# A change to a kernel

A Trainium2 kernel in Tile. Each change is traced through the code before it is run; then its result is given, and at the end why.

## The inputs

From the reference program:

~~~python
D_MODEL = 1024
BATCH = 1
SEQ = 512
DEPTH = 2
HEAD_DIM = 64
MIX_WIDTH = D_MODEL
A_HEADS = 4
DIFF_QK_DIM = HEAD_DIM // 2
DIFF_V_DIM = HEAD_DIM
B_HEADS = 6
C_HEADS = 6
DILATED_PATTERNS = ((128, 1), (512, 4), (2048, 16))
Q_BLOCK = 128
ROPE_THETA = 10000.0
D_FF = 2816
CONV_WIDTH = 3
NORM_EPS = 1e-6
SUBLN_EPS = 1e-5
FORGET_BIAS_INIT = 4.0
A_Q = A_HEADS * 2 * DIFF_QK_DIM
A_K = A_HEADS * 2 * DIFF_QK_DIM
A_V = A_HEADS * DIFF_V_DIM
B_W = B_HEADS * HEAD_DIM
C_W = C_HEADS * HEAD_DIM
IN_COLS = A_Q + A_K + A_V + 3 * B_W + 3 * C_W + C_HEADS
DEPTH_2 = 1
CHUNK = 64
N_MEM = 256
D_MIX = D_MODEL
D_RNN = D_MIX // 2
D_ATT = D_MIX - D_RNN
N_RNN_BLOCKS = 8
RNN_BLOCK = D_RNN // N_RNN_BLOCKS
CONV_WIDTH_2 = 4
RG_LRU_C = 8.0
N_ATT_HEADS = 8
ATT_HEAD_DIM = D_ATT // N_ATT_HEADS
LEFT_CHUNKS = 8
BAND = (LEFT_CHUNKS + 1) * CHUNK
REL_CLIP = 128
N_XHEADS = 4
XHEAD_DIM = D_MODEL // N_XHEADS
N_GROUPS = 4
EXPERTS_PER_GROUP = 8
N_EXPERTS = N_GROUPS * EXPERTS_PER_GROUP
def setup_inputs(seed=0):
    out = dict(first_inputs(seed))
    for name, value in second_inputs(seed + 1).items():
        if name != "x":
            out[name + "_2"] = value
    return out
def setup_inputs(seed=0):
    import zlib
    import numpy as np
    out = dict(_drawn_inputs(seed))
    spreads = {}
    factors = {'g_attn': 3.802,
     'subln_g': 3.404,
     'g_mlp': 3.593,
     'conv_b': 3.867,
     'rnn_ba_2': 8.0,
     'rnn_bx_2': 4.858,
     'gn_att_w_2': 3.18,
     'ln2_w_2': 8.0,
     'mem_norm_w_2': 8.0,
     'router_group_b_2': 64.0,
     'router_expert_b_2': 38.352,
     'final_norm_w_2': 7.772,
     'ln3_w_2': 8.0}
    for name, (base, spread) in spreads.items():
        noise = np.random.default_rng([zlib.crc32(name.encode()), seed]).standard_normal(out[name].shape)
        drawn = base * np.exp(spread * noise) if base else spread * noise
        out[name] = jnp.asarray(drawn.astype(out[name].dtype))
    for name, factor in factors.items():
        out[name] = (out[name] * factor).astype(out[name].dtype)
    return out
~~~

## The kernel

This version passes the check below. Parts that the changes do not touch are left out, as marked.

~~~python
import math
from contextlib import ExitStack, contextmanager, nullcontext
import numpy as np
import concourse.bass as bass
import concourse.tile as tile
from concourse import mybir
F32 = mybir.dt.float32
F32R = mybir.dt.float32r
I32 = mybir.dt.int32
AF = mybir.ActivationFunctionType
ALU = mybir.AluOpType
PSUM = bass.MemoryType.PSUM
P = 128
T = 512
D = 1024
KD = D // P
NT = T // P
DFF = 2816
KF = DFF // P
HF = KF // 2
# ... lines 21 to 35 left out
    at = [((j + 0.5) / len(l) + 0.2 * (n > 0), n, f) for n, l in enumerate(lists) for j, f in enumerate(l)]
# ... lines 37 to 62 left out
    def __init__(self, B, nk, dim, scale=None, n=T, pool=None):
        self.B, self.nk, self.dim, self.scale, self.n, self.r = B, nk, dim, scale, n, None
# ... lines 65 to 74 left out
        B = self.B
        n = (s.stop - s.start) // P
        ps = B.pst("sum")[:, :n]
# ... lines 78 to 89 left out
class Block:
    def __init__(self, tc, I, ctx):
        self.tc, self.nc, self.I = tc, tc.nc, I
# ... lines 93 to 95 left out
        self.ps = ctx.enter_context(tc.tile_pool(name="ps", bufs=1, space=PSUM))
# ... lines 97 to 100 left out
        self.wp = self.dense2.enter_context(self.pool("wp"))
# ... lines 102 to 127 left out
        raw = self.wp.tile([P, WCH], F32, tag="wr", name="wr", bufs=3)[:, :n]
        pool, nb = (self.wx, 3) if x else (self.wp, 3)
        hi = pool.tile([P, WCH], F32R, tag="wh", name="wh", bufs=nb)[:, :n]
# ... lines 131 to 144 left out
        mm(ps, wh, ah, start=first, stop=False)
        mm(ps, wh, al, start=False, stop=False)
        mm(ps, wl, ah, start=False, stop=last)
# ... lines 148 to 150 left out
        return self.ps.tile([P, T], F32, tag=tag, name=name, bufs=BANKS[tag])
# ... lines 152 to 163 left out
    def fm(self, ps, w, act, s=slice(0, T), ks=None):
# ... lines 165 to 168 left out
        ps = self.acc()
# ... lines 170 to 179 left out
    def residual(self, srcs, act, kt_n, gate, norms, tail=0, pre=lambda: None, after=None, begun=()):
        nc = self.nc
        def done(n, ps, s):
# ... lines 183 to 189 left out
            if after is not None:
                after(n)
        n0 = len(srcs) - tail
        for n, (ps, w) in enumerate(begun):
# ... lines 194 to 227 left out
        return [self.wchunk(src[kp], 4 * n, x) for kp in range(KD // 4)]
    def tt(self, name, n=T):
        return self.tmp.tile([P, T], F32, tag="t", name=name, bufs=5)[:, :n]
    def lnexp(self):
        self.nc.scalar.preload_act_table_set("natural_log_exp_and_others")
    def rsqrt(self, sums, dim, w, eps=None):
        nc = self.nc
        epst, epsv = (self.epsn, 1e-6) if eps is None else eps
        t = self.vec.tile([P, 4, w], F32, name="rs", tag=f"rs{w}", bufs=4)
        v, y, a, r = (t[:, i] for i in range(4))
        nc.scalar.activation(y, sums, AF.Ln, bias=epst, scale=1.0 / dim)
        nc.vector.tensor_scalar(v, sums, 1.0 / dim, epsv, op0=ALU.mult, op1=ALU.add)
        nc.scalar.activation(y, y, AF.Exp, scale=-0.5)
        nc.vector.scalar_tensor_tensor(a, y, -0.5, y, op0=ALU.mult, op1=ALU.mult)
        nc.vector.tensor_mul(a, a, v)
        nc.vector.scalar_tensor_tensor(r, a, 1.5, y, op0=ALU.add, op1=ALU.mult)
        return r
    def spread(self, r, name="R"):
        R = self.pst(name)
        for j in range(r.shape[1]):
            self.nc.tensor.transpose(R[:, j * P:(j + 1) * P], r[:, j:j + 1].to_broadcast([P, P]), self.ident)
        return R[:, :r.shape[1] * P]
    def hslot(self, k, n=T):
        return (self.hp.tile([P, T], F32R, tag=f"hh{k}", name="hh")[:, :n],
                self.hp.tile([P, T], F32R, tag=f"hl{k}", name="hl")[:, :n])
    def apply(self, k, x, s, R, gain, shift=None, slot=None, keep=None):
        nc = self.nc
        hh, hl = slot
        t = self.tt("hn", s.stop - s.start)
        nc.vector.scalar_tensor_tensor(t, x[:, s], gain[:, k:k + 1], R, op0=ALU.mult, op1=ALU.mult)
        if shift is None:
            nc.scalar.copy(hh[:, s], t)
            nc.vector.tensor_sub(hl[:, s], t, hh[:, s])
        else:
            nc.scalar.activation(hh[:, s], t, AF.Identity, bias=shift[:, k:k + 1])
            nc.vector.scalar_tensor_tensor(hl[:, s], t, shift[:, k:k + 1], hh[:, s], op0=ALU.add, op1=ALU.subtract)
        if keep is not None:
            keep(k, t, s)
    def gsplit(self, src, g, slot):
        nc = self.nc
        nc.scalar.activation(slot[0], src, AF.Identity, scale=g)
        nc.vector.scalar_tensor_tensor(slot[1], src, g, slot[0], op0=ALU.mult, op1=ALU.subtract)
    def spread_to(self, r, t):
        self.nc.scalar.copy(t, self.spread(r))
        return t
    def normed(self, norm, gain, shift=None, keep=None, ahead=AHEAD):
        slots = [self.hslot(k) for k in range(KD)]
        def act_of(hf):
            with self.tc.high_priority(offset=ahead):
                R = self.spread(norm.rstd(hf))
                for k in range(KD):
                    self.apply(k, self.x[k], HALF[hf], R, gain, shift, slots[k], keep)
            return slots
        return slots, act_of
    def mod_begin(self, layer):
        nc = self.nc
        mod = self.vec.tile([P, 48], F32, name="mod", tag="mod", bufs=2)
        bm = self.vec.tile([P, 48], F32, name="bm", tag="bm", bufs=2)
        nc.sync.dma_start(out=bm, in_=self.I["b_mod"][layer])
        return mod, bm
    def mod_part(self, layer, mod, bm, cols, pool=None):
        nc = self.nc
        for j in cols:
            if pool is None:
                w = self.wp.tile([P, WCH], F32, tag="wr", name="wm", bufs=3)[:, :D]
            else:
                w = pool.tile([P, D], F32, tag="wm", name="wm", bufs=4)
            nc.sync.dma_start(out=w, in_=self.I["w_mod"][layer, j])
            nc.vector.scalar_tensor_tensor(w, w, 1.0, self.scb, op0=ALU.mult, op1=ALU.mult, accum_out=mod[:, j:j + 1])
            nc.vector.tensor_add(mod[:, j:j + 1], mod[:, j:j + 1], bm[:, j:j + 1])
    def score(self, i, pairs, bias, st, m=0):
        nc = self.nc
        n = (i + 1) * P
        ps = self.bank("s", "s")[:, :n]
        q = slice(i * P, (i + 1) * P)
        for a, (qs, ks) in enumerate(pairs):
            nc.tensor.matmul(ps, qs[:, q], ks[:, :n], start=a == 0, stop=a == len(pairs) - 1)
        e = self.at.tile([P, n], F32, tag=f"e{i}", name="e", bufs=2)
        lo, den = st[:, m, 0, i:i + 1], st[:, m, 1, i:i + 1]
        nc.vector.tensor_tensor_reduce(out=e, in0=ps, in1=bias, scale=1.0, scalar=3e38,
                                       op0=ALU.add, op1=ALU.min, accum_out=lo)
        nc.scalar.activation(e, e, AF.Exp, bias=lo, scale=-1.0, accum_out=den)
        return e
    def head(self, pairs, bias_of, v_of, out, lam=None, after=None):
        nc = self.nc
        st = self.at.tile([P, 2, 2, NT], F32, tag="st", name="st", bufs=4)
        p, two = {}, []
        def s(i, m):
            e = self.score(i, pairs[m], bias_of(i), st, m)
            two.append(e)
            if m < len(pairs) - 1:
                return
            nc.vector.reciprocal(st[:, :len(pairs), 1, i], st[:, :len(pairs), 1, i])
            p[i] = two[0]
            if lam is not None:
                nc.vector.tensor_mul(st[:, 1, 1, i:i + 1], st[:, 1, 1, i:i + 1], lam)
                nc.scalar.mul(e, e, st[:, 1, 1, i:i + 1])
                nc.vector.scalar_tensor_tensor(p[i], p[i], st[:, 0, 1, i:i + 1], e, op0=ALU.mult, op1=ALU.subtract)
            else:
                if i == NT - 1:
                    nc.scalar.mul(e, e, st[:, 0, 1, i:i + 1])
# ... lines 329 to 335 stand in the diff
        groups = [(0,), (1, 3), (2,)]
        at, hl, po = {}, {}, []
        def turn(g):
            pt, c = self.pst(), 0
            for j in g:
                at[j] = c
                for i in range(j, NT):
                    nc.tensor.transpose(pt[:, c:c + P], p[i][:, j * P:(j + 1) * P], self.ident)
                    c += P
            ph = self.at.tile([P, T], F32R, tag="ph", name="ph", bufs=2)[:, :c]
            pl = self.at.tile([P, T], F32R, tag="pl", name="pl", bufs=2)[:, :c]
            self.split(pt[:, :c], ph, pl)
            hl[g] = (ph, pl)
        def product(g):
            if not po:
                po.append(self.bank("pv", "pv"))
            for h in hl[g]:
                for j in g:
                    n = (NT - j) * P
                    nc.tensor.matmul(po[0][:, j * P:], v_of(j), h[:, at[j]:at[j] + n], start=j == 0 and h is hl[g][0],
                                     stop=h is hl[g][1] and j == groups[-1][-1])
        def end():
            product(groups[2])
            t = self.tt("ot")[:64]
            nc.scalar.copy(t, po[0][64:128, :])
            nc.vector.tensor_add(out, po[0][0:64, :], t)
            if after is not None:
                after()
        def mid(a):
            turn(groups[a])
            product(groups[a - 1])
        return [lambda: turn(groups[0]), lambda: mid(1), lambda: mid(2), end]
    def tm_pieces(self, groups, ntt=NT):
        mm = self.nc.tensor.matmul
        todo, slow = [], []
        ws = None
        for gi, (src, n, act, each, end, more) in enumerate(groups):
            ws = ws if ws is not None else self.wtm(src, n)
            nws = None
            for tt in range(ntt):
                s = slice(tt * P, (tt + 1) * P)
                ps = self.acc()[:, :n]
                for k in range(KD):
                    wh, wl = ws[k // 4]
                    ah, al = act[k]
                    w = slice(k % 4 * n, (k % 4 + 1) * n)
                    mm(ps, ah[:, s], wh[:, w], start=k == 0, stop=False)
                    mm(ps, ah[:, s], wl[:, w], start=False, stop=False)
                    mm(ps, al[:, s], wh[:, w], start=False, stop=k == KD - 1)
                    if k == KD - 1:
                        each(tt, ps)
                    if k % 2:
                        yield True
                    if k % 2 and (tt > 0 or k > 4):
                        l = todo if todo and k in (1, 5) else slow
                        if l:
                            yield l.pop(0)() or True
                if tt == 1 and gi + 1 < len(groups):
                    nws = [self.wchunk(groups[gi + 1][0][0], 4 * groups[gi + 1][1])]
            if nws is not None:
                with self.tc.high_priority(offset=AHEAD):
                    nws.append(self.wchunk(groups[gi + 1][0][1], 4 * groups[gi + 1][1]))
            ws = nws
            todo += end()
            slow += more()
        todo += slow
        while todo:
            yield todo.pop(0)() or True
    def operands(self, qk, kind, qscale, out, mark, second=None):
        nc = self.nc
        d = 32 if kind == "A" else 64
        n = P // d
        op = lambda: self.at.tile([P, T], F32R, tag="op", name="op", bufs=self.nop)
        S = []
        def turned(a):
            pt = self.pst()
            for tt in range(NT):
                nc.tensor.transpose(pt[:, tt * P:(tt + 1) * P], qk[tt][:, a * P:(a + 1) * P], self.ident)
            return pt
        def queries():
# ... lines 416 to 454 left out
    def qk_copy(self, ps, r=None):
# ... lines 456 to 462 left out
        for tt, ps in enumerate(pss):
# ... lines 464 to 469 left out
def first_block(B, debug=None):
# ... lines 471 to 473 left out
    nc, I = B.nc, B.I
# ... lines 475 to 503 left out
        for j, ps in enumerate(B.linear_tm(I["xv_w"][c], mn, ntt=2)):
# ... lines 505 to 508 left out
def first_block_(B, const, debug):
    tc, nc, I = B.tc, B.nc, B.I
    B.scb = const.tile([P, D], F32, name="scb")
    B.epss = const.tile([P, 1], F32, name="epss")
# ... lines 513 to 550 left out
    B.strip = B.cload("strip", [P, T], const)
    B.bbias = B.cload("bbias", [P, T], const)
    B.ropeA = B.cload("ropeA", [P, NT, 2, 32], const)
    B.ropeB = B.cload("ropeB", [P, NT, 2, 64], const)
    B.ltri = B.cload("ltri1", [P, P], const)
    B.oneblk = B.cload("oneblk", [P, 2], const)
    wb = pro
    for layer in range(2):
# ... lines 559 to 567 left out
        nc.sync.dma_start(out=lp.rearrange("p a b -> p (a b)"), in_=bcast(I["lam"][layer], 128))
# ... lines 569 to 576 left out
        lam = lv[:, 2:3]
# ... lines 578 to 587 left out
        with B.pool("op") as op:
            o = [op.tile([P, T], F32, name=f"o{k}") for k in range(KD)]
            with B.pool("at") as at:
                B.at, B.nop = at, 14
                begun, oh = attention(B, layer, h, first, o, lam, sg, fb, late, I["w_out"][layer])
# ... lines 593 to 616 left out
        with B.pool("mlp") as mp:
            z = {}
            for f in range(KF):
# ... lines 620 to 628 left out
                                               op0=ALU.mult, op1=ALU.add)
                if f > 0:
                    pu = B.linear_fm(up[f], h, KD)
                last = nc.scalar.activation(y, y, AF.Silu)
                nc.vector.tensor_mul(y, y, pu)
                zh = mp.tile([P, T], F32R, tag=f"zh{f % HF}", name="zh")
                zl = mp.tile([P, T], F32R, tag=f"zl{f % HF}", name="zl")
                B.split(y, zh, zl)
                z[f % HF] = (zh, zl)
                if layer == 0:
                    late(1)
                    if f % 2 == 1:
                        B.mod_part(1, *mods[1], range(f // 2 * 48 // 11, (f // 2 + 1) * 48 // 11))
                down = [I["w_down"][layer, f // HF, n] for n in range(KD)]
                if f == HF - 1:
                    for n in range(KD):
                        ps = B.linear_fm(down[n], z, HF)
                        nc.vector.scalar_tensor_tensor(B.x[n], ps, mod[:, 40 + n:41 + n], B.x[n],
                                                       op0=ALU.mult, op1=ALU.add)
                elif f == KF - 1:
                    with tc.issue_after(last.ins):
                        B.lnexp()
                    if layer == 0:
                        got = B.residual(down, z, HF, mod[:, 40:48], nms, 1, lambda: B.wtm(I["w_qkv"][1, 0], x=True))
                    else:
                        h2 = [B.hslot(k) for k in range(KD)]
                        B.residual(down, z, HF, mod[:, 40:48], nms, after=None if debug is not None else
                                   lambda n: B.gsplit(B.x[n], gg[:, n:n + 1], h2[n]))
        nm = nms[0]
        if debug is not None and layer == debug[1] and debug[0] == "x":
            for k in range(KD):
                nc.sync.dma_start(out=I["dbg"][k], in_=B.x[k])
            wb.close()
            return
    return nms, gf, h2, wb
def log1p_exp_neg(nc, a, e, u):
    nc.scalar.activation(e, a, AF.Exp, scale=-1.0)
    nc.vector.tensor_scalar(u, e, 1.0, None, op0=ALU.add)
    nc.scalar.activation(a, u, AF.Ln)
    nc.vector.tensor_scalar(u, u, -1.0, None, op0=ALU.add)
    nc.vector.tensor_sub(u, e, u)
    nc.scalar.activation(e, a, AF.Exp, scale=-1.0)
    nc.vector.tensor_mul(u, u, e)
    nc.vector.tensor_add(a, a, u)
def attention(B, layer, h, first, o, lam, sg, fb, late, w_out):
    tc, nc, I, at = B.tc, B.nc, B.I, B.at
    w = I["w_qkv"][layer]
    B.acc_set(False)
    strip_of = lambda i: B.strip[:, T - (i + 1) * P:]
    bbias_of = lambda i: B.bbias[:, T - (i + 1) * P:]
    V, qk, QK, st = {}, {}, {}, {}
    fz = at.tile([P, NT, 6], F32, tag="fz", name="fz", bufs=1)
    def decayed(f, S, M2, S2):
        nc.gpsimd.tensor_copy(S2[:64], S[:64])
        nc.gpsimd.tensor_copy(S2[64:66], B.ones[64:66, :1].to_broadcast([2, T]))
        nc.scalar.copy(M2[64:66], st["f"][f // 4][32 * (f % 4):32 * (f % 4) + 2])
        return S2[:66], M2[:66]
    def unit(u):
        qk[u], QK[u] = [], []
        def each(tt, ps):
            if u < 5:
                cs, d = (B.ropeA, 32) if u < 2 else (B.ropeB, 64)
                qk[u].append(B.rope(ps[:, :256], d, cs[:, tt]))
            else:
                qk[u].append(B.qk_copy(ps))
            if u == FU:
                nc.vector.tensor_add(fz[:, tt], ps[:, 256:], fb)
        def end():
            return B.operands(qk[u], "A" if u < 2 else "B", -(32 ** -0.5) if u < 2 else -0.125, QK[u], f"q{u}",
                              (lambda j, *a: decayed(2 * u - 10 + j, *a)) if u >= 5 else None)
        src = I["w_c0"][layer] if u == FU else w[u - (u > FU)]
        return src, 262 if u == FU else 256, h, each, end, (lambda: forget_rows(B, fz, st)) if u == FU else list
    def values(c):
        def each(tt, ps):
            if tt == 0:
                V[c] = [at.tile([P, 4, 2, 64], F32R, tag=f"v{j}", name="v", bufs=2) for j in range(NT)]
            B.v_split([ps], V[c][tt:])
        return w[7 + c], 256, h, each, lambda: [lambda: f"v{c}"], list
    def head(hd):
        u, s = hd // 2, hd % 2
        v = lambda j: V[hd // 4][j][:, hd % 4]
        out = o[u][s * 64:(s + 1) * 64]
        if u < 2:
            return B.head(QK[u][2 * s:2 * s + 2], strip_of, v, out, lam)
        return B.head([QK[u][s]], bbias_of if u < 5 else strip_of, v, out)
    oh, begun = [], []
    def ends():
        def ready(k):
            oh.append(B.hslot(k))
            B.split(o[k], *oh[k])
        for k in range(6):
            ready(k)
        yield True
        for n in range(3):
            begun.append((B.acc() if n < 2 else B.bank("s", "s"), B.wtile(w_out[n], KD)))
            for k in range(6):
                B.fm(*begun[n], oh, ks=[k])
                yield True
            if n == 1:
                yield "o6"
                ready(6)
                for a in range(2):
                    B.fm(*begun[a], oh, ks=[6])
                    yield True
        B.fm(*begun[2], oh, ks=[6])
        yield True
    def pieces():
        yield from B.tm_pieces([unit(1), unit(2), values(1), unit(3), unit(4), values(2), unit(5), unit(6),
                                values(3), unit(7)])
        yield from ends()
    for tt, ps in enumerate(first):
        u0 = unit(0) if tt == 0 else u0
        u0[3](tt, ps)
    turns = u0[4]()
    v0 = values(0)
    for tt, ps in enumerate(B.linear_tm(v0[0], h)):
        v0[3](tt, ps)
        for f in turns[tt * len(turns) // NT:(tt + 1) * len(turns) // NT]:
            f()
    with tc.manual_schedule(engines={mybir.EngineType.PE}):
        fill = Filler(pieces(), 192)
        left, more = [], []
        for _ in range(LEAD):
            fill.step()
        for g in range(17):
            if g < 16:
                if g % 2 == 0 and g:
                    fill.upto(f"q{g // 2}")
                steps, rest = head(g)
            else:
                steps, rest = [], []
            if g % 4 == 1:
                fill.upto(f"v{g // 4}") if g > 1 else None
            mods = [lambda: late(1)] * MODS[g]
            fill.weave(interleave(steps, left, more, mods), sum(SHARE[:g + 1]) / sum(SHARE) if g < 14 else 1 + (g - 13) / 24)
            left = rest
            more = subln(B, o[g // 2 - 1], sg) if g in (2, 4) else []
        fill.rest()
    oh.append(B.hslot(7))
    B.split(o[7], *oh[7])
    return begun, oh
def subln(B, o, sg):
    nc = B.nc
    st = {}
    def sums():
        sq = B.tt("sq")
        nc.scalar.activation(sq, o, AF.Square)
        ps = B.pst("sum")[:, :2 * NT]
        for j in range(NT):
            nc.tensor.matmul(ps[:, 2 * j:2 * j + 2], sq[:, j * P:(j + 1) * P], B.oneblk, start=True, stop=True)
        r = B.rsqrt(ps, 64, 2 * NT, (B.epss, 1e-5))
        st["w"] = w = B.tt("rw")
        nc.vector.tensor_copy(w.rearrange("p (a d) -> p a d", d=64), r[:, :, None].to_broadcast([P, 2 * NT, 64]))
    def scale():
        w = st["w"]
        R = B.pst("R")
        for j in range(NT):
            nc.tensor.transpose(R[:, j * P:(j + 1) * P], w[:, j * P:(j + 1) * P], B.ident)
        nc.vector.scalar_tensor_tensor(o, o, sg, R, op0=ALU.mult, op1=ALU.mult)
    return [sums, scale]
def forget_rows(B, fz, st):
    nc, at = B.nc, B.at
    sm = lambda nm, dt=F32: at.tile([P, NT, 6], dt, tag=nm, name=nm, bufs=1)
    f2 = lambda t: t.rearrange("p a b -> p (a b)")
    hl, ts = [], {}
    out = st["f"] = []
    def logs():
        a, e, u = sm("fa"), sm("fe"), sm("fu")
# ... lines 797 to 804 left out
        ps = B.pst()[:, :NT * 6]
# ... lines 806 to 826 left out
def second_block_dense(B, first, h3, debug=None):
    tc, nc, I = B.tc, B.nc, B.I
# ... lines 829 to 831 left out
    with ExitStack() as xs:
# ... lines 833 to 856 left out
        for hd in range(4):
            es = []
            st = xa.tile([P, 2, NT], F32, tag="st", name="st", bufs=4)
            for i in range(NT):
                ps = B.bank("s", "s")[:, :256]
                s = slice(i * P, (i + 1) * P)
                for a in range(2):
                    k = 2 * hd + a
# ... lines 865 to 883 left out
            for n in range(2):
                ps = B.bank("pv", "pv")
                f = slice((2 * hd + n) * P, (2 * hd + n + 1) * P)
                for j in range(2):
                    B.mm3(ps, vm[j][0][:, f], vm[j][1][:, f], *pt2[j], j == 0, j == 1)
                oh.append(B.hslot(2 * hd + n))
# ... lines 890 to 892 left out
    B.residual([I["xo_w"][n] for n in range(KD)], oh, KD, None, [nm], after=h3())
    return nm
def mixer2(B, first):
    tc, nc, I = B.tc, B.nc, B.I
# ... lines 897 to 1015 left out
def chunk_attention(B, at, h, r12, gn, ya, nr, Rr, st):
    tc, nc, I = B.tc, B.nc, B.I
    w = I["w_qkv2"]
    V, qk, QK, Y = {}, {}, {}, {}
    def unit(u):
        qk[u], QK[u] = [], []
        return (w[u], 256, h, lambda tt, ps: qk[u].append(B.qk_copy(ps, r12[:, tt:tt + 1])),
                lambda: B.operands(qk[u], "B", -0.125, QK[u], f"q{u}"), list)
# ... lines 1024 to 1029 left out
    def head(hd):
        u, s = hd // 2, hd % 2
        if s == 0:
            Y[u] = at.tile([P, T], F32, tag="y", name="y", bufs=2)
        sb = at.tile([P, T], F32, tag="strip", name="strip", bufs=2)
        nc.sync.dma_start(out=sb, in_=I["rel"][hd])
        nc.vector.tensor_scalar(sb, sb, -1.0, None, op0=ALU.mult)
        nc.vector.memset(sb[0:64, T - 64:], BIG)
        def after():
            if u == 0:
                B.spread_to(nr.rstd(), Rr)
                st["na"] = Norm(B, 4, 512)
            st["na"].add(u, Y[u], slice(0, T))
            B.gsplit(Y[u], gn[:, 4 + u:5 + u], ya[u])
        return B.head([QK[u][s]], lambda i: sb[:, T - (i + 1) * P:],
                      lambda j: V[hd // 4][j][:, hd % 4], Y[u][s * 64:(s + 1) * 64], after=after if s else None)
    u0, v0 = unit(0), values(0)
    for tt, ps in enumerate(B.linear_tm(u0[0], h)):
        u0[3](tt, ps)
    turns = u0[4]()
    for tt, ps in enumerate(B.linear_tm(v0[0], h)):
# ... lines 1051 to 1053 left out
    with tc.manual_schedule(engines={mybir.EngineType.PE}):
        fill = Filler(B.tm_pieces([unit(1), unit(2), values(1), unit(3)]), 72)
        left = []
        for g in range(9):
            steps, rest = [], []
            if g < 8:
                if g % 2 == 0 and g:
                    fill.upto(f"q{g // 2}")
                steps, rest = head(g)
            if g == 5:
                fill.upto("v1")
            fill.weave(interleave(steps, left), (g + 1) / 6)
# ... lines 1066 to 1079 left out
        nc, I = B.nc, B.I
        self.B = B
        wr = mp.tile([P, KD, 36], F32, name="wrt")
        self.wh = mp.tile([P, KD, 36], F32R, name="wrh")
# ... lines 1084 to 1092 left out
        self.slot = mp.tile([P, 1], F32, name="slot")
# ... lines 1094 to 1119 left out
        B, nc, small, mp = self.B, self.B.nc, self.small, late
        self.late = late
        ps = self.ps
# ... lines 1123 to 1204 left out
class Experts:
    def __init__(self, B, er, hd, y2, nr, nh, nw=2):
        self.B, self.er0, self.er, self.hd, self.y2, self.nr, self.nh, self.nw = B, er, er, hd, y2, nr, nh, nw
# ... lines 1208 to 1212 left out
    def gather(self, i, ix):
        self.B.nc.gpsimd.indirect_dma_start(out=self.gx[i], out_offset=None, in_=self.hd[:, :],
# ... lines 1215 to 1219 left out
            return self.er0.tile([P, D], F32, tag="wr", name="ewr", bufs=self.nr)
        return self.er.tile([P, D], F32, tag="wr", name="ewr", bufs=self.nr1)
    def halves(self, raw):
        nc = self.B.nc
        hi = self.er.tile([P, D], F32R, tag="wh", name="ewh", bufs=self.nh)
# ... lines 1225 to 1233 left out
        self.B.nc.sync.dma_start(out=raw, in_=src)
        return self.halves(raw)
    def run(self, i, gu, dn, sidx, w, r, y=None, then=lambda: None):
        B, nc, wk = self.B, self.B.nc, self.wk
# ... lines 1238 to 1289 left out
def overflow(B, rt, ex, mp, hd, y2):
    tc, nc, I = B.tc, B.nc, B.I
# ... lines 1292 to 1296 left out
    with tc.If(rv > CAP):
        with tc.tile_pool(name="ov", bufs=1) as ov:
            one = Experts(B, ov, hd, y2, 1, 1, 1)
# ... lines 1300 to 1352 left out
def moe_block(B, dense, out):
    tc, nc, I = B.tc, B.nc, B.I
    with ExitStack() as cx:
        dr = cx.enter_context(tc.tile_pool(name="dr", bufs=1, space=bass.MemoryType.DRAM))
        hd = dr.tile([T, D], F32, name="hd")
# ... lines 1358 to 1361 left out
        def h3():
            st["ex"] = Experts(B, cx.enter_context(B.pool("er0", side="right")), hd, y2, NRAW, NH)
# ... lines 1364 to 1370 left out
            def after(n):
# ... lines 1372 to 1384 left out
                if n % 2:
                    c = slice((n - 1) * P, (n + 1) * P)
                    for d, t in ((hd, ht), (y2, xt)):
                        nc.gpsimd.dma_start(out=d.rearrange("(t p) d -> p t d", p=P)[:, :, c], in_=t)
            return after
# ... lines 1390 to 1393 left out
        with tc.high_priority(offset=AHEAD):
# ... lines 1395 to 1400 left out
        with tc.high_priority(offset=AHEAD):
# ... lines 1402 to 1404 left out
        overflow(B, rt, ex, late, hd, y2)
# ... lines 1406 to 1467 left out
def build(tc, I, out):
    with ExitStack() as ctx:
        dr = ctx.enter_context(tc.tile_pool(name="drm", bufs=1, space=bass.MemoryType.DRAM))
        B = Block(tc, I, ctx)
        B.kd = dr.tile([KD, P, 256], F32, name="kd")
        B.vd = dr.tile([2, P, D], F32, name="vd")
# ... lines 1474 to 1477 left out
        B.nc.sync.dma_start(out=B.I["dbg"][k], in_=B.x[k])
# ... lines 1479 to 1508 left out
def layout1(i):
# ... lines 1510 to 1523 left out
    A["lam"] = i["diff_lambda"].reshape(2, 1, 128)
# ... lines 1525 to 1578 left out
    wr = np.concatenate([g("router_group_w")[0], g("router_expert_w")[0].transpose(1, 0, 2).reshape(D, NE)], 1)
# ... lines 1580 to 1596 left out
    arrays, I = {}, {}
# ... lines 1598 to 1601 left out
        I[name] = nc.dram_tensor(f"in_{name}_dram", a.shape, F32, kind="ExternalInput").ap()
# ... lines 1603 to 1607 left out
~~~

## The check

Each version is built for the chip and then run in the instruction-level simulator with its race detector on. The run must end, and the outputs must be finite and agree with the reference within bounds. A version can fail by a data race, a semaphore race, a deadlock, NaN or inf, wrong values, a read of memory that it has not written, or a refusal by the build. The simulator fills memory that was never written with NaN and refuses most reads of bytes that still belong to an earlier tile. Tile gives a tile its slot at its first write; tiles of one tag take their slots in the order in which the code first writes them, while other ready work may be reordered; a deadlock over slots is found when the kernel is built.

## Change 1, to the kernel above

~~~diff
--- before.py
+++ after.py
@@ -329,7 +329,7 @@
                 else:
                     nc.vector.tensor_scalar(e, e, st[:, 0, 1, i:i + 1], None, op0=ALU.mult)
             two.clear()
-        steps = [lambda i=i, m=m: s(i, m) for i in range(NT) for m in range(len(pairs))]
+        steps = [lambda i=i, m=m: s(i, m) for i in reversed(range(NT)) for m in range(len(pairs))]
         return steps, self.pv(p, v_of, out, after)
     def pv(self, p, v_of, out, after):
         nc = self.nc
~~~

### Trace

1. The diff has one hunk, in `head`: the `steps` list now runs `i` as 3, 2, 1, 0 instead of 0, 1, 2, 3, with `m` still the inner loop. It touches the order of the score matmuls into PSUM tag `s`, the first writes of SBUF tags `e3` to `e0` (`bufs=2` each), the columns of `st`, and the filling of dictionary `p`. No shape or operand changes.

2. Do the values survive? `score` takes `q = slice(i * P, (i + 1) * P)`, `n = (i + 1) * P` and `bias_of(i)` from its own `i`. `two` collects one `i` at a time, because `m` is inner and `two.clear()` ends each group. For i=3, `two` holds e3(m0) and e3(m1), then clears; i=2 follows. `p[i] = two[0]` is keyed by `i`, and `i == NT - 1` tests the value rather than the position. Wrong values are closed by the per-`i` indexing.

3. Does `pv` read a `p[i]` before it is written? `rest` goes into `left = rest` and is woven in the next trip of `g`, after all steps of its own head. All four entries exist by then. Closed.

4. How long is each `e` slot held? For heads 0 to 3 (`u < 2`), `pairs` has two entries, so each `i` writes two tiles of `e{i}`, filling both slots. The m1 tile ends at `scalar_tensor_tensor(p[i], p[i], ..., e, ...)`. The m0 tile is `p[i]` and lives until its last transpose. With `groups = [(0,), (1, 3), (2,)]` and `for i in range(j, NT)`, `p[0]` ends in `turn(groups[0])`, `p[1]` in `mid(1)`, and `p[2]` and `p[3]` in `mid(2)`, which transposes column 2 for i=2 and i=3.

5. Where does head g's `pv` stand among head g+1's scores? The visible position in `interleave` is `(j + 0.5) / len(l) + 0.2 * (n > 0)`; its ordering lines are left out, but the key indicates a sort by it. Eight steps stand at 0.0625, 0.1875, 0.3125, 0.4375, 0.5625, 0.6875, 0.8125, 0.9375. The four `left` pieces stand at 0.325, 0.575, 0.825, 1.075; `mid(2)` is at 0.825.

6. Old order at g=1: s(2,0) and s(2,1) are at 0.5625 and 0.6875, s(3,0) at 0.8125 and s(3,1) at 0.9375. The second e3 tile comes after `mid(2)`. The second e2 tile comes before it, by one score pair: its reduction waits with its bank while only s(3,0) must still pass before `mid(2)`. One waiting bank leaves another for s(3,0).

7. New order at g=1: s(3,0) 0.0625, s(3,1) 0.1875, s(2,0) 0.3125, `turn(0)` 0.325, s(2,1) 0.4375, s(1,0) 0.5625, `mid(1)` 0.575, s(1,1) 0.6875, s(0,0) 0.8125, `mid(2)` 0.825, s(0,1) 0.9375. Head 0 holds one e3 slot as `p[3]`. Head 1's s(3,0) takes the other. The `tensor_tensor_reduce` of s(3,1) is the first write of a third e3 tile and needs the slot of head 0's `p[3]`, which only `mid(2)` frees.

8. Can TensorE reach `mid(2)` meanwhile? `manual_schedule(engines={mybir.EngineType.PE})` keeps TensorE in code order. s(3,1)'s PSUM bank stays held because its reader cannot start. s(2,0) uses another bank and finishes. s(2,1) then fills a bank whose reader needs an e2 slot; head 0's `p[2]` holds that, also until `mid(2)`. Two `s` banks are now stuck, and s(1,0), s(1,1) and s(0,0) must each get a bank before `mid(2)`.

9. How many `s` banks are there? `BANKS` is left out. The Trainium skill's PSUM page gives eight banks of 2 KiB per partition, and these must also serve the accumulators (`begun` keeps two alive), `pv` and the transposes, so two for `s` is likely. With two, s(1,0) waits for s(3,1) or s(2,1), those wait for `mid(2)`, and `mid(2)` waits behind s(1,0): a closed cycle. With three handed out freely, the remaining scores could squeeze through the third if VectorE work were reordered around both blocked reductions.

10. Single-pair heads (g from 4, and `chunk_attention`) write one `e{i}` per head, so two slots cover the current and previous head. They close. `st` with `bufs=4` spans heads unchanged.

11. The ranking has one fault: the slot cycle at g=1 over e3, e2 and the `s` banks, met when the build allocates slots. It depends on the unseen bank count, but the old order had one waiting score before `mid(2)` and the new one has two. The forecast is a deadlock.

Verdict before the run: it deadlocks (chance of passing: 14 in 100).

### Result

The version deadlocked.

~~~text
DeadlockException: Deadlock detected!
Tile wh_1779 (needed by I-1782, InstTensorCopy from kernel.py::133) is waiting for a slot of tag 'wh' (without tag= or offset=, a tile's tag is its name) of pool 'wp' (bufs=3); all of that tag's slots are held by wh_1397, wh_1507, wh_1660.
Tile wr_2163 (needed by I-2166, InstDMACopy from kernel.py::132) is waiting for a slot of tag 'wr' (without tag= or offset=, a tile's tag is its name) of pool 'wp' (bufs=3); all of that tag's slots are held by wr_1778, wr_1925, wr_2030.
Tile e_1560 (needed by I-1561, InstCustomDveAnt from kernel.py::307) is waiting for a slot of tag 'e3' of pool 'at' (bufs=2); all of that tag's slots are held by e_1366, e_1528.
Tile s_1642 (needed by I-1643, InstMatmult from kernel.py::304) is waiting for a slot of tag 's' (without tag= or offset=, a tile's tag is its name) of pool 'ps' (bufs=2); all of that tag's slots are held by s_1558, s_1627.
Tile e_1629 (needed by I-1630, InstCustomDveAnt from kernel.py::307) is waiting for a slot of tag 'e2' of pool 'at' (bufs=2); all of that tag's slots are held by e_1411, e_1581.
If the tiles on a line above must be live at the same time, raise bufs= for their tag or give some of them another tag.
  line 1604, in kernel: with tile.TileContext(nc) as tc:
~~~

## Trying a fix

Steps 7 to 9 found it. `e3` write e_1560 lacks a slot (e_1366, e_1528 hold both), e_1629 likewise in `e2` (e_1411, e_1581); s_1558 and s_1627 fill both `s` banks against s_1642. The short-lived second map needs its own slot, at little SBUF cost.

~~~diff
--- before.py
+++ after.py
@@ -303,5 +303,6 @@
         for a, (qs, ks) in enumerate(pairs):
             nc.tensor.matmul(ps, qs[:, q], ks[:, :n], start=a == 0, stop=a == len(pairs) - 1)
-        e = self.at.tile([P, n], F32, tag=f"e{i}", name="e", bufs=2)
+        k = NT - 1 if m else i
+        e = self.at.tile([P, (k + 1) * P], F32, tag=f"e{k}", name="e", bufs=(1, 1, 2, 3)[k])[:, :n]
         lo, den = st[:, m, 0, i:i + 1], st[:, m, 1, i:i + 1]
         nc.vector.tensor_tensor_reduce(out=e, in0=ps, in1=bias, scale=1.0, scalar=3e38,
~~~

Tag `e3` holds two `p[3]` and one passing m1 map, so s(3,1) and s(2,1) need no `mid(2)`. One `e0` slot is free after `turn(0)`; one `e1` slot makes s(1,0) wait only for the following `mid(1)`, with one bank held. The tags grow from 10 to 10.5 KiB per partition. A full SBUF, or a left-out line of `interleave` that orders pieces otherwise, remains the risk; the cycle itself should be gone. Chance of passing: 80 in 100.

The patched version was refused by the build.

~~~text
ValueError: Not enough space for pool "at" with 75.3125 kb per partition, max_allocated=0 in MemoryType.SB. There was 75.125 kb per partition left
  Pool allocated at kernel.py:591
  line 1606, in kernel: build(tc, I, out)
  line 1470, in build: with ExitStack() as ctx:
~~~

### A second try, on top of the first

The first try's patch fell short on space; the build stopped before the deadlock could be retested. Pool `at` asks 75.3125 kb per partition with 75.125 left: 0.1875 over, and the patch had added 0.5, from 10 to 10.5 (`e0` 0.5, `e1` 1, `e2` 3, `e3` 6). The separate `e0` slot is unneeded. A head's `p[0]` is first written after the previous `p[3]`'s turn has come near its end, and is last read in the next `turn(groups[0])`. It can therefore use the third `e3` slot. The next s(3,1) then waits for that turn with one `s` bank, while s(2,0), the only score in between, uses the other. The final m1 map follows `mid(2)`, which frees the older `p[3]`. The repair must return at least 0.1875 kb; this one returns the whole 0.5 kb.

~~~diff
--- before.py
+++ after.py
@@ -303,6 +303,6 @@
         for a, (qs, ks) in enumerate(pairs):
             nc.tensor.matmul(ps, qs[:, q], ks[:, :n], start=a == 0, stop=a == len(pairs) - 1)
-        k = NT - 1 if m else i
-        e = self.at.tile([P, (k + 1) * P], F32, tag=f"e{k}", name="e", bufs=(1, 1, 2, 3)[k])[:, :n]
+        k = NT - 1 if m or i == 0 else i
+        e = self.at.tile([P, (k + 1) * P], F32, tag=f"e{k}", name="e", bufs=k)[:, :n]
         lo, den = st[:, m, 0, i:i + 1], st[:, m, 1, i:i + 1]
         nc.vector.tensor_tensor_reduce(out=e, in0=ps, in1=bias, scale=1.0, scalar=3e38,
~~~

One `e1` slot, two `e2` and three `e3` make 1 + 3 + 6 = 10 kb, the original sum, so both users of `score` should fit. Before `turn(groups[0])` only s(3,1) waits; before `mid(1)` only s(1,0). One `s` bank stays available each time. The placement relies on s(0,1) following `mid(2)` and on the likely sort in `interleave`, so a slot cycle is the remaining risk. Chance of passing: 84 in 100.

The patched version passed the check.

The run confirms that the deadlock is gone and the 10 kb fit; the patched version was not run on a chip. It cures the fault for the check and keeps the descending order. It gives up overlap: `e1` has one slot and `e0` none. "after the previous `p[3]`'s turn has come near its end" is false for two-pair heads: s(0,0), at 0.8125, precedes `mid(2)`, the older `p[3]`'s last turn. There `p[0]` takes the `e3` slot that the passing m1 maps have left, and only s(0,1) needs the slot that `mid(2)` frees. The positions rest on left-out lines of `interleave`.

## Why change 1 failed

The rule is slot and bank arithmetic from the code: on TensorE, which keeps code order under `manual_schedule`, fewer tiles may wait for a later release than their tag has banks, if another score must still pass. The message gives two `s` banks.

In ascending order the waiting second scores came one at a time. `turn(groups[0])`, `mid(1)` and `mid(2)` each released one, with a single further score standing before that release.

On a chip. The build stops while the instructions are being ordered, so no program exists and nothing reaches a chip.

The trace in hindsight. The forecast was right. Steps 7 and 8 decided it, and both hold.

Recounting gives the same positions, 0.0625 to 0.9375 and 0.325 to 1.075, and the same release points.

Step 9 rested on the left-out `BANKS`; `bufs=2` for `s` in the message settles it. Step 5 rested on the left-out ordering in `interleave`, and step 8 on TensorE keeping code order; the named holders fit both. What three banks would do is not run. Step 6 named only the e2 wait; in the old order e0 and e1 wait likewise, one at a time. Its "by one score pair" is wrong: between s(2,1) and `mid(2)` stands one score, s(3,0), as its next words have it.

The patched version runs every head descending, single-pair heads included, and passes. It does so with other slot counts.

To carry over. When a change reorders loop steps that are woven with an earlier head's releasing pieces, count how many blocked tiles hold a PSUM bank at once before each release on the in-order engine, and compare that with the bank count of their tag.
